# A change to a kernel

A Trainium2 kernel in raw Bass. Each change is traced through the code before it is run; then its result is given, and at the end why.

## The inputs

From the reference program:

~~~python
D_MODEL = 1024
BATCH = 1
SEQ = 512
DEPTH = 2
GRID_W = 64
CTX_LEN = 256
N_MIXERS = 4
GROUP_W = D_MODEL // N_MIXERS
MIX_W = N_MIXERS * GROUP_W
HEAD_DIM = 64
N_FOURIER = GROUP_W // HEAD_DIM
N_DIFF = GROUP_W // HEAD_DIM
DIFF_QK = HEAD_DIM // 2
DIFF_V = HEAD_DIM
N_NA = GROUP_W // HEAD_DIM
NA_KH_MAX = 8
NA_KW = 16
N_GMLP = GROUP_W // HEAD_DIM
CHUNK = 128
D_FF = 2816
CONV_W = 3
ROPE_BASE = 10000.0
Q_BLOCK = 128
EPS = 1e-6
IN_W = GROUP_W + 3 * GROUP_W + 3 * GROUP_W + 2 * GROUP_W
A_HEADS = 8
A_KV_HEADS = 2
A_HEAD_DIM = 64
A_WIDTH = A_HEADS * A_HEAD_DIM
IDX_HEADS = 8
IDX_DIM = 32
TOPK_MAX = 256
ROPE_THETA = 500000.0
ROPE_FRACTION = 4
SC_WIDTH = 512
SC_CONV = 3
RW_HEADS = 8
RW_HEAD_DIM = 64
RW_WIDTH = RW_HEADS * RW_HEAD_DIM
RW_W_LORA = 64
RW_A_LORA = 64
RW_G_LORA = 128
RW_IN = 3 * RW_WIDTH + RW_W_LORA + RW_A_LORA + RW_G_LORA
RW_GN_EPS = 64e-5
N_BRANCH = 3
BRANCH_WIDTH = 512
FFN_CONV = 3
RMS_EPS = 1e-6
POS_OFFSET_MAX = 4096
N_IN = sum(IN_SIZES)
def setup_inputs(seed=0):
    out = dict(first_inputs(seed))
    for name, value in second_inputs(seed + 1).items():
        if name != "x":
            out[name + "_2"] = value
    return out
def setup_inputs(seed=0):
    import zlib
    import numpy as np
    out = dict(_drawn_inputs(seed))
    spreads = {}
    factors = {'g_mix': 4.42,
     'g_ffn': 3.213,
     'diff_qn': 8.0,
     'diff_kn': 8.0,
     'diff_subln': 19.977,
     'na_qn': 8.0,
     'na_kn': 8.0,
     'na_rpb': 44.782,
     'gmlp_norm': 7.207,
     'gmlp_b': 7.324,
     'ffn_conv_b': 3.436,
     'b_gate_2': 7.65,
     'rw_k_k_2': 197.639,
     'rw_ln_w_2': 40.448,
     'rw_ln_b_2': 36.51,
     'norm_ffn_2': 13.396,
     'norm_final_2': 23.195,
     'norm_mix_2': 2.927,
     'rw_r_k_2': 3.626}
    for name, (base, spread) in spreads.items():
        noise = np.random.default_rng([zlib.crc32(name.encode()), seed]).standard_normal(out[name].shape)
        drawn = base * np.exp(spread * noise) if base else spread * noise
        out[name] = jnp.asarray(drawn.astype(out[name].dtype))
    for name, factor in factors.items():
        out[name] = (out[name] * factor).astype(out[name].dtype)
    return out
~~~

## The kernel

This version passes the check below. Parts that the changes do not touch are left out, as marked.

~~~python
from contextlib import ExitStack
import math
import numpy as np
import concourse.bass as bass
from concourse import mybir
F32 = mybir.dt.float32
F32R = mybir.dt.float32r
I32 = mybir.dt.int32
ALU = mybir.AluOpType
ACT = mybir.ActivationFunctionType
AX = mybir.AxisListType.X
MUL, ADD, SUB, MAXO, MINO = ALU.mult, ALU.add, ALU.subtract, ALU.max, ALU.min
P = 128
# ... lines 14 to 34 left out
def constant_columns():
# ... lines 36 to 53 left out
    parts["cos1"] = np.tile(np.cos(ang).T.astype(np.float32), (8, 1))
    sin = np.sin(ang).T.astype(np.float32)
# ... lines 56 to 67 left out
    at, cols = {}, 0
    for k, v in parts.items():
        at[k] = (cols, v.shape[1])
# ... lines 71 to 94 left out
    def up(self, *point):
        self.count += 1
        assert self.value.setdefault(point, self.count) == self.count, point
        return self.sem, 1
    def at(self, *point):
        return self.sem, self.value[point] if Counting.over else self.value.get(point, 0)
# ... lines 101 to 107 left out
    def wait_ge(self, *pairs):
        for sem, value in pairs:
            if self.seen.get(sem.name, 0) < value:
                self.seen[sem.name] = value
                self.e.wait_ge(sem, value)
def program(nc, d):
    ctx = ExitStack()
    with ctx:
# ... lines 116 to 150 left out
        ps = ctx.enter_context(nc.psum_tensor("ps", [P, 8, 512], F32))
# ... lines 152 to 199 left out
        silu_a, mod_a, sq_a, norm_a, h_a, pw_a, lin_a, head_a, loc_a, soft_a, wt_a, pv_a, sub_a, whi_a, split_a, ffn_a, rope_a, idx_a, rw_a, gate_a = (
            signal(n) for n in ("silu_a", "mod_a", "sq_a", "norm_a", "h_a", "pw_a", "lin_a", "head_a", "loc_a", "soft_a", "wt_a", "pv_a", "sub_a",
                                "whi_a", "split_a", "ffn_a", "rope_a", "idx_a", "rw_a", "gate_a"))
        mod_v, lam_v, u_v, hs_v, pw_v, lin_v, head_v, rot_v, loc_v, soft_v, wt_v, sub_v, wlo_v, split_v, res_v, ffn_v, rope_v, idx_v, rw_v, gate_v = (
            signal(n) for n in ("mod_v", "lam_v", "u_v", "hs_v", "pw_v", "lin_v", "head_v", "rot_v", "loc_v", "soft_v", "wt_v", "sub_v",
                                "wlo_v", "split_v", "res_v", "ffn_v", "rope_v", "idx_v", "rw_v", "gate_v"))
# ... lines 206 to 227 left out
        def scalar_squares(e, w, tag, k, segs, buf, nbuf, *ready):
            for i, (x, _, n, _) in enumerate(segs):
                if square_by_act(k, i):
                    s = k * len(segs) + i
                    w.wait_ge(*ready)
# ... lines 233 to 235 left out
        def gpsimd_squares(e, w, tag, k, segs, buf, nbuf, *ready):
            for i, (x, _, n, _) in enumerate(segs):
                if not square_by_act(k, i):
                    s = k * len(segs) + i
                    w.wait_ge(*ready)
# ... lines 241 to 245 left out
        def scalar_sums(e, w, tag, k, segs, buf, nbuf, *ready):
            w.wait_ge(*ready)
# ... lines 248 to 257 left out
        def tensor_sums(e, w, tag, segs, buf, nbuf, *ready):
            for slot, made in ((0, [sq_g.at(tag, "sum", 6)]), (sum_slot(7, nbuf), [sq_a.at(tag, 7, i) for i in range(len(segs))])):
                for i, (_, c, n, _) in enumerate(segs):
                    w.wait_ge(made[i % len(made)], *ready)
                    e.matmul(bank(6 + i)[:, 0:n], C("ones"), buf(slot)[:, c:c + n], start=slot == 0,
                             stop=slot != 0).then_inc(*sum_mm.up(tag, 7 if slot else "first", i))
        def scalar_inverse_root(e, w, tag, segs, r, *ready):
            parts = tag == (0, "mix")
            for i, (_, _, n, _) in enumerate(segs):
                w.wait_ge(sum_mm.at(tag, "all" if parts else 7, len(segs) - 1), *ready)
# ... lines 268 to 409 left out
        def vector_lam(e, w, l):
            lv = lamv[:, 128 * l:128 * l + 128].rearrange("p (a b c) -> p a b c", a=2, b=2)
# ... lines 412 to 415 left out
            e.tensor_tensor(l2, lv[:, :, 0, :], lv[:, :, 1, :], MUL).then_inc(*lam_v.up(l, "prod"))
# ... lines 417 to 489 left out
        Y = ar[:, 0:6144].rearrange("p (j t) -> p j t", j=8)
# ... lines 491 to 734 left out
        def att_units(l):
# ... lines 736 to 738 left out
            for g in range(len(groups) + 1):
                if g < len(groups):
                    out += [(groups[g][0], "diff", hh, *groups[g][1:]) for hh in range(2)]
# ... lines 742 to 750 left out
        def turns_of(l, u, a):
            jt, sort, hh, qi, kind = att_units(l)[u]
            if sort == "diff" and a:
                return []
            return [(range(0, 3), 4), (range(3, 6), 5)] if kind == "lat" else [(range(0, 2), 4 + (hh or a))]
# ... lines 756 to 764 left out
        def weights_to(l, u, a):
            jt, sort, hh, qi, kind = att_units(l)[u]
            before = [x for x in range(u) if att_units(l)[x][1] == sort and has_values(l, x)]
            return WT[sort][a if hh is None else hh], [pv_mm.at(l, before[-1])] if before else []
# ... lines 769 to 841 left out
        def tensor_attend(e, w, l):
# ... lines 843 to 845 left out
            def scores(u):
                jt, sort, hh, qi, kind = units[u]
# ... lines 848 to 856 left out
                for c, d_ in kcols:
                    for a in range(2):
                        r = slice(64 * hh + 32 * a, 64 * hh + 32 * a + 32) if sort == "diff" else slice(64 * a, 64 * a + 64)
# ... lines 860 to 864 left out
            def turn(u, a):
                jt, sort, hh, qi, kind = units[u]
# ... lines 867 to 876 left out
            def values(u):
                jt, sort, hh, qi, kind = units[u]
# ... lines 879 to 962 left out
        def vector_attend(e, w, l):
# ... lines 964 to 966 left out
            def weights(u):
                jt, sort, hh, qi, kind = units[u]
# ... lines 969 to 978 left out
            def bias(u, a):
                jt, sort, hh, qi, kind = units[u]
# ... lines 981 to 1001 left out
            def item(it):
                if it[0] == "stat":
# ... lines 1004 to 1009 left out
                    e.tensor_scalar(rs[:, a:b, :], rs[:, a:b, :], 1 / 64, None, MUL).then_inc(*loc_v.up(l, "mean", a))
# ... lines 1011 to 1018 left out
                if it[0] == "product":
                    j, buf = it[1], sub_buf(l, it[1])
                    y = Y[:, j, 0:buf.shape[1]]
# ... lines 1022 to 1026 left out
                if it[0] == "gm":
# ... lines 1028 to 1035 left out
                    e.tensor_tensor(Y[:, 6 + f, a * 128:b * 128], u, PF[:, 8 + f, a * 128:b * 128], MUL).then_inc(*loc_v.up(l, *it, "y"))
# ... lines 1037 to 1041 left out
                else:
                    e.tensor_copy(Y[:, f, c0:c0 + n], bank(7)[:, 0:n]).then_inc(*loc_v.up(l, *it, "out"))
# ... lines 1044 to 1059 left out
        def scalar_attend(e, w, l):
# ... lines 1061 to 1093 left out
            def mixed(u):
                jt, sort, hh, qi, kind = units[u]
                if has_values(l, u):
                    qc = qi * 128 + (512 if kind == "ctx" else 0)
                    w.wait_ge(pv_mm.at(l, u))
                    e.activation(Y[:, (2 if sort == "diff" else 4) + jt, qc:qc + 128], bank(6)[:, 0:128], ACT.Copy).then_inc(*pv_a.up(l, u))
            def item(it):
                if it[0] == "stat":
                    a, b = it[1][0], it[1][-1] + 1
                    w.wait_ge(loc_v.at(l, "mean", a))
# ... lines 1104 to 1106 left out
                elif it[0] == "sq":
                    j, buf = it[1], sub_buf(l, it[1])
                    w.wait_ge(pv_a.at(l, last_diff(l, j)))
                    e.activation(buf, Y[:, j, 0:buf.shape[1]], ACT.Square).then_inc(*sub_a.up(l, j, "sq"))
# ... lines 1111 to 1200 left out
        VIEWS = [[(j, view, job[3]) for j, job in enumerate(jobs) for view in job[2]] for jobs in JOBS]
# ... lines 1202 to 1249 left out
        def scalar_feed(e, w, L, n, *ready):
            if n < len(VIEWS[L]):
                view, wh, _ = weights_of(L, n)
                w.wait_ge(landed(("fed", L, VIEWS[L][n][0])), *ready)
# ... lines 1254 to 1257 left out
                else:
                    last = len(VIEWS[L - 1]) - 1
                    w.wait_ge(fed.at(L - 1, last if L == 2 else last - (last - n) % 3))
# ... lines 1261 to 1281 left out
        def tensor_fed(e, w, L, n, out, pieces, ready, order=None):
# ... lines 1283 to 1285 left out
            for at, k in enumerate(order or range(K)):
                w.wait_ge(*ready(k))
# ... lines 1288 to 1292 left out
        def tensor_fed_two(e, w, L, n, outs, pieces, high_ready, low_ready_, order=None):
# ... lines 1294 to 1318 left out
        def y_made(l, k):
            last = len(att_units(l)) - 1
            own = {0: [loc_v.at(l, "fp", p, 0, "out") for p in range(2 - l)], 1: [loc_v.at(l, "fp", p, 1, "out") for p in range(2 - l)],
                   2: [sub_v.at(l, 2)], 3: [sub_v.at(l, 3)], 4: [pv_a.at(l, last)], 5: [pv_a.at(l, last)],
                   6: [loc_v.at(l, "gm", 0, c, "y") for c in ([(0, 4), (4, 6)] if l == 0 else [(0, 4)])],
                   7: [loc_v.at(l, "gm", 1, c, "y") for c in ([(0, 4), (4, 6)] if l == 0 else [(0, 4)])]}
            return [*own[k], *own[6], *own[7], pv_a.at(l, last)]
# ... lines 1326 to 1329 left out
        def tensor_out(e, w, l):
            last = len(att_units(l)) - 1
            segs = segs_of(l)
            for jj in range(8):
                if jj >= 3:
                    w.wait_ge(res_v.at(l, "out", jj - 3, len(segs) - 1))
                else:
                    w.wait_ge(*scores_taken(l, last, 0), *scores_taken(l, last, 1), *last_turned(l))
# ... lines 1338 to 1344 left out
            tensor_sums(e, w, (l, "ffn"), segs, sq_buf_y, 5, pv_a.at(l, last), sub_a.at(l, 3, "ln", 1 - l))
        def scalar_out(e, w, l):
# ... lines 1347 to 1349 left out
            for k in Y_ORDER[1:]:
                w.wait_ge(*y_made(l, k))
                e.activation(YH[:, k, 0:n], Y[:, k, 0:n], ACT.Copy).then_inc(*split_a.up(l, "yh", k))
# ... lines 1353 to 1356 left out
        def vector_out(e, w, l):
            n = 768 if l == 0 else 512
            MOD = mods(l)[0]
            for k in Y_ORDER:
                if k == Y_ORDER[0]:
                    w.wait_ge(*y_made(l, k))
                    e.tensor_copy(YH[:, k, 0:n], Y[:, k, 0:n]).then_inc(*split_v.up(l, "yh", k))
# ... lines 1364 to 1366 left out
                e.tensor_tensor(YL[:, k, 0:n], Y[:, k, 0:n], YH[:, k, 0:n].bitcast(F32), SUB).then_inc(*split_v.up(l, "yl", k))
# ... lines 1368 to 1393 left out
        def vector_ffn_norm(e, w, L):
# ... lines 1395 to 1398 left out
            def plain(k):
                for i, (X, c, m, s) in enumerate(segs_of(L)):
# ... lines 1401 to 1403 left out
                    e.scalar_tensor_tensor(out=f_plain(L, k)[:, c:c + m], in0=X[:, k, :], scalar=GF[:, k, s:s + 1] if L < 2 else
# ... lines 1405 to 1549 left out
                        tensor_keep(e, w, 2 * (TURN[L]["up", 0, 0] % 3), 5 if L else 2)
                        tensor_fed_two(e, w, L, n, [ffn_psum(L, "up", 0, j) for j in range(2)], pieces, lambda k: f_high(L, k),
                                       lambda k: f_low(L, k))
# ... lines 1553 to 1556 left out
                        tensor_fed(e, w, L, n + j, ffn_psum(L, "up", x, j), pieces, lambda k: [])
# ... lines 1558 to 1606 left out
        def vector_ffn(e, w, L, beside):
            N = width(L)
            for what, x, n in ffn_steps(L):
                if what == "down":
# ... lines 1611 to 1613 left out
                    for jj in range(8):
                        vector_feed(e, w, L, n + jj + 3)
                        pr = ffn_psum(L, "down", x, jj)
                        for i, (X, c, m, s) in enumerate(segs_of(L)):
                            w.wait_ge(fed.at(L, n + jj))
                            point = (L, "ffn", jj, i) if lastc else (L, "ffn", x, jj, i)
                            if L < 2:
                                e.scalar_tensor_tensor(out=X[:, jj, :], in0=pr[:, c:c + m], scalar=mods(L)[0][:, 40 + jj, s:s + 1],
                                                       in1=X[:, jj, :], op0=MUL, op1=ADD).then_inc(*res_v.up(*point))
                            else:
                                e.tensor_tensor(X[:, jj, :], X[:, jj, :], pr[:, c:c + m], ADD).then_inc(*res_v.up(*point))
                    continue
                for j in range(2):
# ... lines 1627 to 1631 left out
                    for c, m in cols_of(L):
                        last = (c, m) == cols_of(L)[-1]
# ... lines 1634 to 1637 left out
                        for q, (src, a, dst) in enumerate(taps):
                            if q:
                                w.wait_ge(ffn_v.at(L, "tap", x, j, c))
                            e.scalar_tensor_tensor(out=dst, in0=src, scalar=conv_cols(L, ch, a), in1=dst, op0=MUL,
                                                   op1=ADD).then_inc(*(ffn_v.up(L, "tap", x, j, c) if q == 0 else
                                                                       ffn_v.up(L, "conv", x, j) if last else ffn_v.up(L, "seg", x, j)))
# ... lines 1644 to 1817 left out
        def attend2_plan():
# ... lines 1819 to 1821 left out
            rows = [(sc, {2: 1, 4: 2, 6: 3}.get(r, 0), None, 1, rounds.get(r, {}), 0) for r, sc in enumerate(scored)]
            for s in range(19):
                rows.append((None, 0, s if s < 16 else None, 2 if s == 0 else 1 if s < 16 else 0, rounds.get(7 + s, {}), {0: 1, 7: 2, 11: 3}.get(s, 0)))
            out, h, done = [], 0, {1: 0, 2: 0, 3: 0}
            for sc, acc, u, halves, rnd, sel in rows:
# ... lines 1827 to 1852 left out
        def tensor_attend2(e, w, L):
            def index(qi, j):
# ... lines 1855 to 1859 left out
                for r in range(4):
                    rows = slice(32 * r, 32 * r + 32)
                    e.matmul(bank(r)[:, 0:n], QI[rows, j, qi * 128:qi * 128 + 128], KI[rows, 0, 0:n], start=True,
# ... lines 1863 to 1882 left out
            def scores(u):
# ... lines 1884 to 1886 left out
                w.wait_ge(soft_v.at(L, u - 2, "masked") if u >= 2 else idx_a.at(L, "relu", 3, 7))
                for a in range(2):
                    rows = slice(64 * a, 64 * a + 64)
                    mm = e.matmul(scores2(u)[:, a, 0:n], Q[rows, jt, qi * 128:qi * 128 + 128], KK[rows, kv, 0:n], start=True, stop=True)
# ... lines 1891 to 1978 left out
        def vector_attend2(e, w, L):
            def masked(u):
                qi, jt = ATT2[u]
                n, x = 128 * (qi + 1), E2(u)
                mask = MB[:, qi, 0:n].rearrange("p (o c) -> p o c", o=1).to_broadcast([P, 2, n])
                w.wait_ge(qk_mm.at(L, u), idx_v.at(L, "mb", qi))
                w.wait_ge(*([turn_mm.at(L, u - 3, a) for a in range(2)] if u >= 3 else [idx_mm.at(L, "acc", 3)]))
                e.tensor_tensor(x[:, :, 0:n], scores2(u)[:, :, 0:n], mask, ADD).then_inc(*soft_v.up(L, u, "masked"))
                w.wait_ge(soft_v.at(L, u, "masked"))
                if u >= 8:
                    w.wait_ge(soft_a.at(L, u - 8, "exp", 1))
                e.tensor_reduce(stat2(u)[0], x[:, :, 0:n], AX, MINO).then_inc(*soft_v.up(L, u, "least"))
# ... lines 1991 to 2027 left out
            for s, (sc, acc, _, halves, rounds, sel) in enumerate(PLAN2):
                u, t, v = units_at(s)
                before = units_at(s - 1)[0]
                if u is not None:
                    masked(u)
# ... lines 2033 to 2047 left out
                ft, nm = conv_of(x)
                cu, u = conv_bufs(ft)
                if nm == 0:
                    w.wait_ge(idx_a.at(L, "conv", x), idx_a.at(L, "conv", x - 1))
                    e.tensor_tensor(cu, cu, u, MUL).then_inc(*qm_g.up(L, "prod", ft))
                elif nm == 1:
                    y = Y2[:, 4 + ft, :]
                    w.wait_ge(idx_a.at(L, "conv", x), idx_v.at(L, "tap0", ft))
                    e.tensor_tensor(y, y, u, MUL).then_inc(*qm_g.up(L, "yb", ft))
            for s, (sc, acc, _, halves, _, _) in enumerate(PLAN2):
                u, t, v = units_at(s)
                if sc and sc[1] == 0:
                    qi = sc[0]
                    w.wait_ge(*([idx_mm.at(L, "acc", qi - 1)] if qi > 1 else
                                [lin_v.at(L, "wi"), rot_v.at(L, P_VALUES - 1, "out"), rot_v.at(L, P_VALUES - 2, "out")]))
                    e.tensor_tensor(DI, C("ident").rearrange("p (o c) -> p o c", o=1).to_broadcast([P, 8, 128]),
                                    WI[:, qi, :].rearrange("p (h o) -> p h o", o=1).to_broadcast([P, 8, 128]), MUL).then_inc(*qm_g.up(L, "di", qi))
                for y in halves:
                    if y % 2:
                        gated(y // 2)
                    else:
                        gpsimd_feed(e, w, L, F_CONV + 2 + y // 2)
        def attended(L):
            return [pv_a.at(L, len(ATT2) - 1), qm_g.at(L, "yb", 3)]
        LW, LG = C("cos1"), C("sin1")
        omu, oka = tiny[:, 0:14], tiny[:, 14:18]
        def cells(o, n=512):
            return ar[:, B0 + o:B0 + o + n]
        R, KF, VV, KN, AA, LL, GT = (cells(512 * i) for i in range(7))
        GG, BON = [cells(512 * i) for i in (7, 8)], [cells(512 * i) for i in (9, 10)]
        at, bt, kt, rt = (cells(512 * i) for i in range(11, 15))
        def mats(o):
            return cells(o).rearrange("p (z c) -> p z c", z=8)
        def paired(o):
            return cells(o, 1024).rearrange("p (z x c) -> p z x c", z=8, x=2)
        AW, BR = paired(7680), paired(8704)
        atk, W1, btk, RBT = AW[:, :, 0, :], AW[:, :, 1, :], BR[:, :, 0, :], BR[:, :, 1, :]
        ktk, vtk, AT, RKT, XS, Mt, Nt = (mats(9728 + 512 * i) for i in range(7))
        MN = cells(9728 + 512 * 5, 1024).rearrange("p (x z c) -> p z x c", x=2, z=8)
        T2 = cells(13312, 1024).rearrange("p (x z c) -> p x z c", x=2, z=8)
        TM, TTM = T2[:, 0, :, :], T2[:, 1, :, :]
        OFF = cells(14336, 2560).rearrange("p (v z c) -> p v z c", v=5, z=8)
        AKT, EG = Mt, AT
        TLW, TSQ, TLP, TGI, TU, TYT, TYC = ((hcf[:, 512 * i:512 * i + 512] if i < 4 else xcf[:, 512 * i - 2048:512 * i - 1536]) for i in range(7))
        def many(name, n=8):
            return C(name).rearrange("p (o c) -> p o c", o=1).to_broadcast([P, n, 64])
        def by(ap, n=64):
# ... lines 2095 to 2103 stand in the diff
            for again in range(2):
                turn = 0
                for name, n in BACK:
                    turn += n == 2 and turn % 2
                    b = turn % 6
                    at_[name] = (b, sorted({last.get(b + i, (0, "")) for i in range(n)}, key=str))
                    for i in range(n):
                        last[b + i] = (again, name)
                    turn += n
            return {name: (b, [(again - 1, x) for again, x in before]) for name, (b, before) in at_.items()}
        BACK_BANK = back_banks()
        def front_bank(name, pp=1):
            return bank({"k": 4, "r": 5}[name]) if pp == 0 and name in ("k", "r") else bank(FRONT_BANK[name])
        def back_ps(name, n=1):
            b = BACK_BANK[name][0]
            return ps[:, b:b + n, :].rearrange("p b c -> p (b c)")
        def split_ps(name):
            b = BACK_BANK[name][0]
            return ps[:, b:b + 2, 0:256].rearrange("p x (t c) -> p t x c", t=4)
        def back_taken(L, pp, name):
            if name[0] in ("X", "S") or name[:3] == "tok" or name == "W1":
                return [rw_a.at(L, pp, *name) if name[0] == "X" else rw_v.at(L, pp, *name) if name[0] == "S" else rw_a.at(L, pp, name)]
            if name == "MN":
                return [rw_a.at(L, pp, "M"), rw_v.at(L, pp, "N")]
            if name in ("mean", "var"):
# ... lines 2129 to 2136 stand in the diff
                out += back_taken(L, pp + before, x) if pp + before >= 0 else [*attended(L), rw_v.at(L, 0, "K"), rw_v.at(L, 0, "R")]
            return out
        def tensor_finish(e, w, L, pp):
            def free(name):
                return back_free(L, pp + 1, name) if pp < 3 else [rw_v.at(L, pp, "yT")]
            def out(name):
                return back_ps(name) if pp < 3 else bank(0 if name == "mean" else 2)
            w.wait_ge(*free("mean"), rw_v.at(L, pp, "yT"))
            e.matmul(out("mean"), C("b64"), TYT, start=True, stop=True).then_inc(*rw_mm.up(L, pp, "mean"))
            yield 1
            w.wait_ge(*free("var"), rw_a.at(L, pp, "yc"))
            e.matmul(out("var"), C("b64"), TYC, start=True, stop=True).then_inc(*rw_mm.up(L, pp, "var"))
            yield 1
        def scalar_finish(e, w, L, pp):
            w.wait_ge(rw_v.at(L, pp, "yd"), *([rw_v.at(L, pp - 1, "yn")] if pp else []))
            e.activation(TYC, TYT, ACT.Square).then_inc(*rw_a.up(L, pp, "yc"))
            yield 1
            if pp >= 2:
                table(e, LOG_EXP)
            w.wait_ge(rw_mm.at(L, pp, "var"))
            e.activation(TYC, back_ps("var") if pp < 3 else bank(2), ACT.Ln, bias=C("e64")).then_inc(*rw_a.up(L, pp, "ln"))
            w.wait_ge(rw_a.at(L, pp, "ln"))
            e.activation(TYC, TYC, ACT.Exp, scale=-0.5).then_inc(*rw_a.up(L, pp, "rstd"))
            yield 1
        def vector_finish(e, w, L, pp):
            f = 4 * (L - 2) + pp
            w.wait_ge(rw_mm.at(L, pp, "mean"), rw_v.at(L, pp, "yT"))
            e.tensor_tensor(TYT, TYT, back_ps("mean") if pp < 3 else bank(0), SUB).then_inc(*rw_v.up(L, pp, "yd"))
            yield 1
            yield 1
            w.wait_ge(rw_a.at(L, pp, "rstd"))
            e.tensor_tensor(TYT, TYT, TYC, MUL).then_inc(*rw_v.up(L, pp, "yn"))
            w.wait_ge(rw_v.at(L, pp, "yn"))
            e.tensor_scalar(TYT, TYT, vc("rw_ln_w_2", f), vc("rw_ln_b_2", f), MUL, ADD).then_inc(*rw_v.up(L, pp, "yl"))
            yield 1
            w.wait_ge(rw_v.at(L, pp, "yl"))
            e.tensor_tensor(TYT, TYT, BON[pp % 2], ADD).then_inc(*rw_v.up(L, pp, "yb"))
            w.wait_ge(rw_v.at(L, pp, "yb"))
            e.tensor_tensor(Y2[:, 8 + pp, :], TYT, GG[pp % 2], MUL).then_inc(*rw_v.up(L, pp, "o"))
            yield 1
        def interleaved(front, back, last=iter(())):
            for _ in front(0):
                pass
            for pp in range(4):
                b, f = back(pp), front(pp + 1) if pp < 3 else last
                next(b)
                for _ in b:
# ... lines 2184 to 2188 left out
        def tensor_rwkv(e, w, L):
# ... lines 2190 to 2194 left out
            def quarter(q, pp, what):
                n = pair_view(pp, what)
                _, wh, wl = weights_of(F, n)
                w.wait_ge(whi_a.at(F, n), low_ready(F, n))
                for k in (2 * q, 2 * q + 1):
                    for x, (ww, h) in enumerate(((wh, PXH[:, k, :]), (wh, h2_low(k)[1]), (wl, PXH[:, k, :]))):
                        mm = e.matmul(front_bank(what, pp), ww[:, k, :], h, start=k == 0 and x == 0, stop=k == 7 and x == 2)
                if q == 3:
                    mm.then_inc(*fed.up(F, n))
            def front(pp):
                c = pp * 128
                if pp == 0:
                    for q in range(4):
                        quarter(q, 0, "k")
                w.wait_ge(rw_v.at(L, pp - 1, "G") if pp else rw_v.at(L, "lw"), (in_lora, 16 * (L - 1)), rw_a.at(L, "tanh"))
                e.matmul(front_bank("w"), lora[0:64, c:c + 128], LW[0:64, :], start=True, stop=True).then_inc(*rw_mm.up(L, pp, "w"))
                w.wait_ge(rw_v.at(L, pp - 1, "bonus") if pp else rw_v.at(L, "lg"))
                e.matmul(front_bank("a"), lora[64:128, c:c + 128], LW[64:128, :], start=True, stop=True).then_inc(*rw_mm.up(L, pp, "a"))
                yield 1
                for q in range(4) if pp else ():
                    w.wait_ge(rw_a.at(L, pp, "lw"))
                    quarter(q, pp, "k")
                    if q < 3:
                        yield 1
                yield 1
                if pp:
                    w.wait_ge(rw_a.at(L, pp, "AA"))
                for q in range(4):
                    quarter(q, pp, "r")
                    if q == 2 + (pp == 0):
                        w.wait_ge(rw_a.at(L, pp, "AA"), rw_v.at(L, pp, "K"), rw_g.at(L, pp, "sq"))
                        e.matmul(front_bank("sq"), C("b64"), TSQ, start=True, stop=True).then_inc(*rw_mm.up(L, pp, "sq"))
                    if q < 3:
                        yield 1
                yield 1
                w.wait_ge(rw_v.at(L, pp, "sq"))
                for q in range(4):
                    quarter(q, pp, "v")
                    if q < 3:
                        yield 1
                yield 1
                w.wait_ge(rw_v.at(L, pp, "R"), rw_v.at(L, pp, "bon"))
                e.matmul(front_bank("bon"), C("b64"), BON[pp % 2], start=True, stop=True).then_inc(*rw_mm.up(L, pp, "bon"))
                yield 1
                w.wait_ge(rw_v.at(L, pp, "V"), rw_a.at(L, "sig"))
                e.matmul(front_bank("g"), lora[:, 512 + c:512 + c + 128], LG, start=True, stop=True).then_inc(*rw_mm.up(L, pp, "g"))
            def back(pp):
# ... lines 2242 to 2257 stand in the diff
                    for t in range(4):
                        mm = e.transpose(pr[:, t * 128:t * 128 + 128], src[:, t * 128:t * 128 + 128], C("ident"))
                    mm.then_inc(*rw_mm.up(L, pp, name))
                gram("AK", kt, at, kt_)
                yield 1
                fin = tensor_finish(e, w, L, pp - 1) if pp else iter(())
                for lv in range(1, 6):
                    for h in range(2):
                        pr = back_ps(("X", lv, h))
                        w.wait_ge(*back_free(L, pp, ("X", lv, h)), rw_g.at(L, pp, "off", lv) if lv > 1 else rw_v.at(L, pp, "off1"),
# ... lines 2268 to 2274 stand in the diff
                        pr = back_ps("W1")
                        w.wait_ge(*back_free(L, pp, "W1"), rw_v.at(L, pp, "AK"), rw_a.at(L, pp, "tok3"))
                        for t, hh, s in UNITS:
                            z = 2 * t + hh
                            mm = e.matmul(pr[rows(s), z * 64:z * 64 + 64], AKT[rows(s), z, :], vtk[rows(s), z, :], start=True, stop=True)
                        mm.then_inc(*rw_mm.up(L, pp, "W1"))
# ... lines 2281 to 2296 stand in the diff
                        gram("RK", kt, rt)
                    yield 1
                pr = back_ps("MN", 2)
                w.wait_ge(*back_free(L, pp, "MN"), rw_v.at(L, pp, "T", 5, 0), rw_v.at(L, pp, "T", 5, 1), rw_a.at(L, pp, "tok0"), rw_a.at(L, pp, "W1"))
                for t, hh, s in UNITS:
                    z = 2 * t + hh
                    mm = e.matmul(pr[rows(s), z * 128:z * 128 + 128], TTM[rows(s), z, :], AW[rows(s), z, :, :].rearrange("p x c -> p (x c)"),
                                  start=True, stop=True)
                mm.then_inc(*rw_mm.up(L, pp, "MN"))
                yield 1
                pr = back_ps("DP", 2)
                w.wait_ge(*back_free(L, pp, "DP"), rw_a.at(L, pp, "M"), rw_v.at(L, pp, "N"), rw_a.at(L, pp, "tok1"), rw_v.at(L, pp, "RB"))
                for t, hh, s in UNITS:
                    o, z = 512 * s + 128 * t, 2 * t + hh
                    mm = e.matmul(pr[rows(hh), o:o + 128], Mt[rows(s), z, :], BR[rows(s), z, :, :].rearrange("p x c -> p (x c)"),
                                  start=True, stop=True)
                mm.then_inc(*rw_mm.up(L, pp, "DP"))
                pr = back_ps("E", 2)
                w.wait_ge(*back_free(L, pp, "E"), rw_a.at(L, pp, "tok2"))
                for t, hh, s in UNITS:
                    o, z = 512 * s + 64 * t, 2 * t + hh
                    e.matmul(pr[rows(hh), o:o + 64], btk[rows(s), z, :], Nt[rows(s), z, :], start=True, stop=False)
                    mm = e.matmul(pr[rows(hh), o:o + 64], ktk[rows(s), z, :], vtk[rows(s), z, :], start=False, stop=True)
                mm.then_inc(*rw_mm.up(L, pp, "E"))
                yield 1
                for c in range(1, 7):
                    w.wait_ge(*back_free(L, pp, ("S", c)), rw_v.at(L, pp, "DT", 1, 0), rw_v.at(L, pp, "S", c - 1) if c > 1 else rw_v.at(L, pp, "E"))
                    e.matmul(back_ps(("S", c))[:, 0:64], DTB[:, c - 1, :], EG[:, c - 1, :], start=True, stop=True).then_inc(*rw_mm.up(L, pp, "S", c))
                    yield 1
                pr = back_ps("Y", 2)
                w.wait_ge(*back_free(L, pp, "Y"), rw_v.at(L, pp, "RK"))
                for t, hh, s in UNITS:
                    c, z = 512 * s + 64 * t, 2 * t + hh
                    o = pr[rows(hh), c:c + 64]
                    e.matmul(o, vtk[rows(s), z, :], RKT[rows(s), z, :], start=True, stop=False)
                    mm = e.matmul(o, Nt[rows(s), z, :], RBT[rows(s), z, :], start=False, stop=True)
                mm.then_inc(*rw_mm.up(L, pp, "Y"))
                w.wait_ge(*back_free(L, pp, "YS"))
                for c in range(1, 8):
                    w.wait_ge(rw_v.at(L, pp, "S", c - 1) if c > 1 else rw_v.at(L, pp, "E"), rw_v.at(L, pp, "P"))
                    for hh in range(2):
                        mm = e.matmul(back_ps("YS")[rows(hh), c * 64:c * 64 + 64], EG[rows(hh), c - 1, :], rt[rows(hh), c * 64:c * 64 + 64],
                                      start=True, stop=True)
                mm.then_inc(*rw_mm.up(L, pp, "YS"))
            interleaved(front, back, tensor_gates0(e, w, L))
        def scalar_rwkv(e, w, L):
            l = L - 2
            def shifted(name, dst, src, f, *ready):
                w.wait_ge(*ready, rw_v.at(L, "omu"))
# ... lines 2346 to 2362 left out
            def front(pp):
# ... lines 2364 to 2369 left out
                w.wait_ge(rw_mm.at(L, pp, "a"), *([rw_v.at(L, pp - 1, "bt")] if pp else []))
# ... lines 2371 to 2403 left out
            def back(pp):
                w.wait_ge(rw_v.at(L, pp, "L"), *([rw_v.at(L, pp - 1, "yT")] if pp else []))
                e.activation(GT, LL, ACT.Exp, scale=-W0).then_inc(*rw_a.up(L, pp, "GT"))
                for name, o in (("tok0", atk), ("tok1", btk), ("tok2", ktk), ("tok3", vtk)):
                    w.wait_ge(rw_mm.at(L, pp, name))
                    e.activation(o, by(back_ps(name)), ACT.Copy).then_inc(*rw_a.up(L, pp, name))
                yield 1
                fin = scalar_finish(e, w, L, pp - 1) if pp else iter(())
                for lv in range(1, 6):
                    for h in range(2):
                        w.wait_ge(rw_mm.at(L, pp, "X", lv, h))
                        if lv > 1:
                            w.wait_ge(rw_mm.at(L, pp, "T", lv - 1, h))
                        e.activation(XS[:, 4 * h:4 * h + 4, :], by(back_ps(("X", lv, h))[:, 0:256]), ACT.Copy).then_inc(*rw_a.up(L, pp, "X", lv, h))
                    if lv == 1:
                        w.wait_ge(rw_mm.at(L, pp, "W1"))
                        e.activation(W1, by(back_ps("W1")), ACT.Copy).then_inc(*rw_a.up(L, pp, "W1"))
# ... lines 2421 to 2424 left out
                e.activation(MN[:, 0:4, :, :], back_ps("MN").rearrange("p (z x c) -> p z x c", z=4, x=2), ACT.Copy).then_inc(*rw_a.up(L, pp, "M"))
# ... lines 2426 to 2430 left out
        def vector_rwkv(e, w, L):
# ... lines 2432 to 2448 left out
            def front(pp):
# ... lines 2450 to 2459 left out
                e.tensor_tensor(TLP, LL, TLW, SUB).then_inc(*rw_v.up(L, pp, "lp"))
                yield 1
                w.wait_ge(rw_a.at(L, pp, "AA"), rw_v.at(L, "oka"))
                e.tensor_scalar(TU, AA, vc("rw_k_a_2", 4 * l + pp), oka[:, pp:pp + 1], MUL, ADD).then_inc(*rw_v.up(L, pp, "u"))
                yield 1
                yield 1
                yield 1
                if pp:
                    keys(pp)
                yield 1
                mine(L, pp, "u")
                e.tensor_tensor(KF, KF, TU, MUL).then_inc(*rw_v.up(L, pp, "kf"))
                yield 1
                yield 1
                w.wait_ge(rw_mm.at(L, pp, "sq"))
                e.tensor_scalar(TSQ, front_bank("sq"), 64.0, 1e-24, MUL, MAXO).then_inc(*rw_v.up(L, pp, "sq"))
                yield 1
                shifted((L, pp, "R"), R, front_bank("r", pp), pp)
                yield 1
                w.wait_ge(rw_a.at(L, pp, "isq"))
                e.tensor_tensor(KN, KN, TSQ, MUL).then_inc(*rw_v.up(L, pp, "kk"))
                mine(L, pp, "kk")
                w.wait_ge(rw_a.at(L, pp, "gp"), *([rw_mm.at(L, pp - 1, "RK")] if pp else []))
                e.scalar_tensor_tensor(out=at, in0=KN, scalar=-1.0, in1=TLP, op0=MUL, op1=MUL).then_inc(*rw_v.up(L, pp, "at"))
                yield 1
                mine(L, pp, "R")
                e.scalar_tensor_tensor(out=BON[pp % 2], in0=R, scalar=vc("rw_r_k_2", 4 * l + pp), in1=KF, op0=MUL, op1=MUL).then_inc(*rw_v.up(L, pp, "bon"))
                e.tensor_tensor(bt, KN, AA, MUL).then_inc(*rw_v.up(L, pp, "b"))
                mine(L, pp, "b")
                w.wait_ge(rw_a.at(L, pp, "gi"))
                e.tensor_tensor(bt, bt, TGI, MUL).then_inc(*rw_v.up(L, pp, "bt"))
                yield 1
                e.tensor_tensor(kt, KF, TGI, MUL).then_inc(*rw_v.up(L, pp, "kt"))
                yield 1
                shifted((L, pp, "V"), VV, front_bank("v"), 8 + pp)
                yield 1
                w.wait_ge(rw_mm.at(L, pp, "bon"))
                mine(L, pp, "V")
                e.scalar_tensor_tensor(out=BON[pp % 2], in0=front_bank("bon"), scalar=64.0, in1=VV, op0=MUL, op1=MUL).then_inc(*rw_v.up(L, pp, "bonus"))
                yield 1
                w.wait_ge(rw_mm.at(L, pp, "g"))
                e.tensor_copy(GG[pp % 2], front_bank("g")).then_inc(*rw_v.up(L, pp, "G"))
            def back(pp):
                def masked(name, dst, mask, event=None):
                    w.wait_ge(rw_mm.at(L, pp, name))
                    e.tensor_tensor(dst.rearrange("p (t x) c -> p t x c", x=2), split_ps(name),
                                    C(mask).rearrange("p (t x c) -> p t x c", t=1, x=1).to_broadcast([P, 4, 2, 64]), MUL).then_inc(*rw_v.up(L, pp, event or name))
# ... lines 2507 to 2513 stand in the diff
                w.wait_ge(rw_a.at(L, pp, "GT"))
                e.tensor_tensor(rt, R, GT, MUL).then_inc(*rw_v.up(L, pp, "rt"))
                yield 1
                fin = vector_finish(e, w, L, pp - 1) if pp else iter(())
                for lv in range(1, 6):
# ... lines 2519 to 2532 stand in the diff
                    yield 1
                w.wait_ge(rw_mm.at(L, pp, "MN"))
                e.tensor_copy(MN[:, 4:8, :, :], bank(BACK_BANK["MN"][0] + 1).rearrange("p (z x c) -> p z x c", z=4, x=2)).then_inc(*rw_v.up(L, pp, "N"))
                yield 1
                ge = GT.rearrange("p (c x) -> p c x", x=64)[:, :, 63:64]
                w.wait_ge(rw_mm.at(L, pp, "DP"))
                dp = back_ps("DP", 2).rearrange("p (s t x c) -> p t s x c", s=2, t=4, x=2)
                for h in range(2):
                    r = slice(64 * h, 64 * h + 64)
                    for s, t0 in ((1, 0), (0, 1)):
                        c0 = 2 * t0 + s - 1
                        e.tensor_tensor(DTB[r, c0:c0 + 5:2, r], dp[r, t0:t0 + 3, s, 0, :],
                                        C("id2")[r].rearrange("p (t c) -> p t c", t=1).to_broadcast([64, 3, 64]), ADD).then_inc(*rw_v.up(L, pp, "DT", h, s))
                w.wait_ge(rw_mm.at(L, pp, "E"), rw_g.at(L, pp, "off", 5))
                e.tensor_tensor(EG.rearrange("p (t s) c -> p t s c", s=2), split_ps("E"),
                                ge.rearrange("p (t s) x -> p t s x", s=2).to_broadcast([P, 4, 2, 64]), MUL).then_inc(*rw_v.up(L, pp, "E"))
                rt4 = rt.rearrange("p (t s c) -> p t s c", t=4, s=2)
                e.tensor_tensor(rt4, rt4, dp[:, :, :, 1, :], ADD).then_inc(*rw_v.up(L, pp, "P"))
                yield 1
                for c in range(1, 7):
                    w.wait_ge(rw_mm.at(L, pp, "S", c))
                    mine(L, pp, "E")
                    e.scalar_tensor_tensor(out=EG[:, c, :], in0=back_ps(("S", c))[:, 0:64], scalar=GT[:, c * 64 + 63:c * 64 + 64], in1=EG[:, c, :],
                                           op0=MUL, op1=ADD).then_inc(*rw_v.up(L, pp, "S", c))
                    yield 1
                w.wait_ge(rw_mm.at(L, pp, "Y"))
                e.tensor_copy(TYT.rearrange("p (t s c) -> p t s c", t=4, s=2), split_ps("Y")).then_inc(*rw_v.up(L, pp, "y0"))
                w.wait_ge(rw_mm.at(L, pp, "YS"))
                mine(L, pp, "y0")
                e.tensor_tensor(TYT[:, 64:512], TYT[:, 64:512], back_ps("YS")[:, 64:512], ADD).then_inc(*rw_v.up(L, pp, "yT"))
            interleaved(front, back)
        def gpsimd_rwkv(e, w, L):
            F = L
            for n in range(3):
                gpsimd_feed(e, w, F, F_PAIR + n)
            def front(pp):
                for _ in range(5):
                    yield 1
                if pp:
                    gpsimd_feed(e, w, F, pair_view(pp + 1, "k"))
                w.wait_ge(rw_v.at(L, pp, "KN"), *([rw_v.at(L, pp - 1, "kk")] if pp else []))
                e.tensor_tensor(TSQ, KN, KN, MUL).then_inc(*rw_g.up(L, pp, "sq"))
                if pp == 0:
                    gpsimd_feed(e, w, F, pair_view(1, "k"))
                for _ in range(4):
                    yield 1
                gpsimd_feed(e, w, F, pair_view(pp + 1, "r"))
# ... lines 2580 to 2582 left out
            def back(pp):
                w.wait_ge(rw_v.at(L, pp, "TM"))
                e.tensor_tensor(TM, TM, many("id2"), ADD).then_inc(*rw_g.up(L, pp, "TM"))
                w.wait_ge(rw_v.at(L, pp, "AT"))
                for lv in range(2, 6):
                    e.tensor_tensor(OFF[:, lv - 1, :, :], AT, many(f"u{lv}"), MUL).then_inc(*rw_g.up(L, pp, "off", lv))
# ... lines 2589 to 2604 left out
        def back_over(L):
            return rw_v.at(L, 3, "yT")
# ... lines 2607 to 2731 left out
                    e.tensor_tensor(u, u, bank(up_bank(g, c)), MUL).then_inc(*gate_v.up(L, "up", g, c))
# ... lines 2733 to 2752 left out
                    e.tensor_tensor(m, m, gate_to(g, c), ADD).then_inc(*gate_g.up(L, "add", g, c))
# ... lines 2754 to 2863 left out
def arrange(x):
    f = {k: np.asarray(v) for k, v in x.items()}
    out = {}
    def feat(a):
        return np.ascontiguousarray(a.T.reshape(8, P, -1).transpose(1, 0, 2))
# ... lines 2869 to 2874 left out
    out["cond"] = np.stack([f["c"][0].reshape(8, P).T, f["c_ctx"].reshape(8, P).T], 2).reshape(P, 16)
# ... lines 2876 to 2881 left out
    def feats(a):
        return a.reshape(-1, P).T
# ... lines 2884 to 2886 left out
    for n_ in ("diff_qn", "diff_kn", "diff_subln", "na_qn", "na_kn"):
        put(n_, np.tile(f[n_], (1, P // f[n_].shape[1])).T)
# ... lines 2889 to 2902 left out
    out["wrow"] = np.concatenate([f["w_ada"][0][:, 20 * 256:].T, f["w_ada"][1][:, :16 * 256].T]).reshape(-1, P, 1024)
# ... lines 2904 to 2943 left out
~~~

## The check

Each version is built for the chip and then run in the instruction-level simulator with its race detector on. The run must end, and the outputs must be finite and agree with the reference within bounds. A version can fail by a data race, a semaphore race, a deadlock, NaN or inf, wrong values, a read of memory that it has not written, or a refusal by the build. The simulator fills memory that was never written with NaN and refuses most reads of bytes that still belong to an earlier tile. The race detector takes semaphore waits and drains, with what follows from them, as order. Queue order serves between TensorE's matmuls and transposes, except in the row-tile case below; on another engine it does not order a compute instruction's write after an earlier compute instruction's read, whatever the distance. It also counts as data races, when nothing orders them, two engines on one PSUM bank and 32-partition quadrant, reads included; two matmuls from different row tiles of one tiling mode into one bank and quadrant; and two Pool instructions in which different Q7 cores both read or both write the same 16 partitions, the cores being counted from each operand's start partition. A wait on an engine's compute instruction covers its earlier compute instructions. Most reads of SBUF or PSUM bytes last written under another tensor's name are refused, padding included.

## Change 1, to the kernel above

~~~diff
--- before.py
+++ after.py
@@ -2095,9 +2095,10 @@
             return ap.rearrange("p (z c) -> p z c", c=n)
         FRONT_BANK = {"w": 6, "a": 7, "k": 6, "r": 7, "sq": 6, "bon": 7, "v": 6, "g": 6}
         def level(lv, x):
-            return [((x, lv, h), 1) for h in range(2)]
-        BACK = ([("TM", 2), ("AT", 2)] + [(f"tok{i}", 1) for i in range(4)] + [("AK", 2)] + level(1, "X") + [("W1", 1), ("mean", 1)] + level(1, "T")
-                + [("RB", 2), ("RK", 2)] + level(2, "X") + [("var", 1)] + level(2, "T") + [y for lv in range(3, 6) for x in "XT" for y in level(lv, x)]
+            return [((x, lv, h), 1) for h in range(2)] if x == "X" else [((x, lv), 2)]
+        BACK = ([("TM", 2), ("AT", 2), ("ATT", 2)] + [(f"tok{i}", 1) for i in range(4)] + [("AK", 2)] + level(1, "X") + [("W1", 1), ("mean", 1)]
+                + level(1, "T") + [("RB", 2), ("RK", 2)] + level(2, "X") + [("var", 1)] + level(2, "T")
+                + [y for lv in range(3, 6) for x in "XT" for y in level(lv, x)]
                 + [("MN", 2), ("DP", 2), ("E", 2)] + [(("S", c), 1) for c in range(1, 7)] + [("Y", 2), ("YS", 1)])
         def back_banks():
             at_, last, turn = {}, {}, 0
@@ -2129,8 +2130,8 @@
                 if pp == 0:
                     return back_free(L, 0, name)
                 return [rw_a.at(L, pp - 1, "ln") if name == "var" else rw_v.at(L, pp - 1, "yd")]
-            last = {"AT": "TTM0", "DP": "P", "Y": "y0", "YS": "yT"}
-            return [rw_v.at(L, pp, *name) if name[0] == "T" and name != "TM" else rw_v.at(L, pp, last[name] if name in last else name)]
+            last = {"AT": "off1", "ATT": "TTM0", "DP": "P", "Y": "y0", "YS": "yT"}
+            return [rw_v.at(L, pp, *name, 1) if name[0] == "T" and name != "TM" else rw_v.at(L, pp, last[name] if name in last else name)]
         def back_free(L, pp, name):
             out = []
             for before, x in BACK_BANK[name][1]:
@@ -2242,16 +2243,17 @@
                 UNITS = [(t, hh, s) for t in range(4) for hh in range(2) for s in range(2)]
                 def rows(s):
                     return slice(64 * s, 64 * s + 64)
-                def gram(name, a, b, *ready):
+                def gram(name, a, b, *ready, across=0):
                     pr = back_ps(name, 2)
                     w.wait_ge(*back_free(L, pp, name), *ready)
                     for t, hh, s in UNITS:
                         c, o = 128 * t + 64 * s, 512 * hh + 64 * t
-                        mm = e.matmul(pr[rows(s), o:o + 64], a[rows(hh), c:c + 64], b[rows(hh), c:c + 64], start=True, stop=True)
+                        mm = e.matmul(pr[rows(s ^ across), o:o + 64], a[rows(hh), c:c + 64], b[rows(hh), c:c + 64], start=True, stop=True)
                     mm.then_inc(*rw_mm.up(L, pp, name))
                 at_, bt_, kt_, rt_ = (rw_v.at(L, pp, x) for x in ("at", "bt", "kt", "rt"))
-                gram("TM", at, bt, at_, bt_)
-                gram("AT", bt, at)
+                gram("TM", at, bt, at_, bt_, across=1)
+                gram("AT", bt, at, across=1)
+                gram("ATT", bt, at)
                 for name, src, ready in (("tok0", at, at_), ("tok1", bt, bt_), ("tok2", kt, kt_), ("tok3", VV, rw_v.at(L, pp, "V"))):
                     pr = back_ps(name)
                     w.wait_ge(*back_free(L, pp, name), ready)
@@ -2268,7 +2270,7 @@
                                   rw_v.at(L, pp, "T", lv - 1, h) if lv > 1 else rw_g.at(L, pp, "TM"))
                         for z in range(4 * h, 4 * h + 4):
                             for s in range(2):
-                                mm = e.matmul(pr[rows(s), (z % 4) * 64:(z % 4) * 64 + 64], OFF[rows(s), lv - 1, z, :], TM[rows(s), z, :],
+                                mm = e.matmul(pr[rows(s), (z % 4) * 64:(z % 4) * 64 + 64], OFF[rows(1 - s), lv - 1, z, :], TM[rows(1 - s), z, :],
                                               start=True, stop=True)
                         mm.then_inc(*rw_mm.up(L, pp, "X", lv, h))
                     if lv == 1:
@@ -2281,16 +2283,16 @@
                     next(fin, None)
                     yield 1
                     for h in range(2):
-                        pr = back_ps(("T", lv, h))
-                        w.wait_ge(*back_free(L, pp, ("T", lv, h)), rw_a.at(L, pp, "X", lv, h),
+                        pr = back_ps(("T", lv), 2)
+                        w.wait_ge(*back_free(L, pp, ("T", lv)), rw_a.at(L, pp, "X", lv, h),
                                   rw_v.at(L, pp, "T", lv - 1, h) if lv > 1 else rw_v.at(L, pp, "TTM"))
                         for z in range(4 * h, 4 * h + 4):
-                            c = (z % 4) * 64
+                            c = z * 64
                             if lv < 5:
                                 for s in range(2):
-                                    e.matmul(pr[rows(s), c:c + 64], TTM[rows(s), z, :], XS[rows(s), z, :], start=True, stop=True)
+                                    e.matmul(pr[rows(1 - s), c:c + 64], TTM[rows(s), z, :], XS[rows(s), z, :], start=True, stop=True)
                             for s in range(2):
-                                mm = e.matmul(pr[rows(s), 256 + c:256 + c + 64], XS[rows(s), z, :], TTM[rows(s), z, :], start=True, stop=True)
+                                mm = e.matmul(pr[rows(s), 512 + c:512 + c + 64], XS[rows(s), z, :], TTM[rows(s), z, :], start=True, stop=True)
                         mm.then_inc(*rw_mm.up(L, pp, "T", lv, h))
                     if lv == 1:
                         gram("RB", bt, rt, rt_)
@@ -2507,7 +2509,7 @@
                 masked("TM", TM, "l0")
                 masked("AT", AT, "su")
                 masked("AT", OFF[:, 0, :, :], "u1", "off1")
-                masked("AT", TTM, "u0", "TTM0")
+                masked("ATT", TTM, "u0", "TTM0")
                 mine(L, pp, "TTM0")
                 e.tensor_tensor(TTM, TTM, many("id2"), ADD).then_inc(*rw_v.up(L, pp, "TTM"))
                 masked("AK", AKT, "su")
@@ -2519,14 +2521,14 @@
                     next(fin, None)
                     yield 1
                     for h in range(2):
-                        hf, pr = slice(4 * h, 4 * h + 4), back_ps(("T", lv, h))
+                        hf, pr = slice(4 * h, 4 * h + 4), back_ps(("T", lv), 2).rearrange("p (x z c) -> p x z c", x=2, z=8)
                         w.wait_ge(rw_mm.at(L, pp, "T", lv, h))
                         mine(*((L, pp, "T", lv - 1, h) if lv > 1 else (L, pp, "TTM")))
                         if lv < 5:
-                            e.tensor_tensor(T2[:, :, hf, :], T2[:, :, hf, :], pr.rearrange("p (x z c) -> p x z c", x=2, z=4),
+                            e.tensor_tensor(T2[:, :, hf, :], T2[:, :, hf, :], pr[:, :, hf, :],
                                             ADD).then_inc(*rw_v.up(L, pp, "T", lv, h))
                         else:
-                            e.tensor_tensor(TTM[:, hf, :], TTM[:, hf, :], by(pr[:, 256:512]), ADD).then_inc(*rw_v.up(L, pp, "T", lv, h))
+                            e.tensor_tensor(TTM[:, hf, :], TTM[:, hf, :], pr[:, 1, hf, :], ADD).then_inc(*rw_v.up(L, pp, "T", lv, h))
                     if lv == 1:
                         masked("RB", RBT, "iu")
                         masked("RK", RKT, "iu")
~~~

### Trace

1. Hunks in order.
   - `level`, `BACK`: X keeps one bank per half `h`; `("T", lv)` becomes one two-bank entry shared by both halves; a new `ATT` pair is added. All banks of `BACK_BANK` are re-dealt over 0 to 5.
   - `back_taken`: `AT` is freed by `off1`, `ATT` by `TTM0`, and `("T", lv)` by `rw_v` point `T, lv, 1`.
   - `gram`: `across` flips the output partition half. `TM` and `AT` are flipped; the new `ATT` is not.
   - X matmuls: operands come from `rows(1 - s)`, output goes to `rows(s)`.
   - T matmuls: TM part to columns `c = z*64` of the first bank at `rows(1 - s)`, TTM part to `512 + c` at `rows(s)`.
   - Vector: `TTM` is made from `ATT`; the T updates read `pr[:, :, hf, :]` or `pr[:, 1, hf, :]` of the two banks.

2. Bank deal by hand (`turn` rounded up to even for n = 2, b = turn % 6).
   - TM 0-1, AT 2-3, ATT 4-5, tok0..3 0,1,2,3, AK 4-5.
   - X1 0,1; W1 2; mean 3; T1 (turn 16) 4-5; RB 0-1; RK 2-3.
   - X2 4,5; var 0; T2 (turn 25 to 26) 2-3; X3 4,5; T3 0-1; X4 2,3; T4 4-5; X5 0,1; T5 2-3.
   - MN 4-5, DP 0-1, E 2-3, S1..S6 4,5,0,1,2,3, Y 4-5, YS 0.
   Every pair starts even, so none runs past bank 5 into the front's 6 and 7. For pp = 0 the front uses 4 and 5 for "k" and "r"; a first user such as ATT waits on `rw_v.at(L, 0, "K"), rw_v.at(L, 0, "R")` through `back_free`. That holds.

3. Names in `back_taken`. `("T", 1)` has `name[0] == "T"` and gives `rw_v.at(L, pp, "T", 1, 1)`, a point the vector increments. `"TM"` is excluded by `name != "TM"`. `"ATT"[0]` is "A" and goes to `last`. `off1` is the second and last read of AT's banks, since `TTM0` now reads `ATT`. Each name resolves to a point with an increment in the printed code.

4. Do the flipped layouts still multiply matching blocks? TM and AT are stored with block s at `rows(1 - s)`. `OFF` is made elementwise from `AT` (or from its PSUM in `off1`), so it is flipped too. X contracts `OFF[rows(1 - s)]` with `TM[rows(1 - s)]` and lands at `rows(s)`, so XS is unflipped, like `TTM` from `ATT`. T contracts `TTM[rows(s)]` with `XS[rows(s)]` and lands at `rows(1 - s)`, which is TM's layout; the second product lands at `rows(s)`, which is TTM's. The masks' per-partition content is in left-out lines, so whether both 64-row halves are alike is not seen. MN uses only `TTM` and `AW` at `rows(s)`, which are unflipped.

5. Row tiles within one bank and quadrant. In `gram` the row tile is hh and the bank is hh (`512 * hh`), with or without `across`. In X, quadrants of `rows(s)` receive only row tile 1 - s. In T, the first bank at `rows(1 - s)` receives only row tile s, and the second bank at `rows(s)` only row tile s. Hence the split over two banks: in one bank the two products would have mixed row tiles. No row-tile conflict arises inside these groups. Each `start=True` here also stops at once, and it clears bits, not data, so the neighbouring half's columns survive.

6. Can tensor and vector be in one T bank together? Trip lv = 1, banks 4-5.
   - Tensor h = 0: z = 0..3, c = 0..192, so it writes columns 0:256 of banks 4 and 5, all four quadrants, then `mm.then_inc(*rw_mm.up(L, pp, "T", lv, h))`.
   - Vector h = 0: `w.wait_ge(rw_mm.at(L, pp, "T", lv, h))`, then it reads `pr[:, :, hf, :]`, columns 0:256 of banks 4 and 5, and increments `rw_v` point T,1,0.
   - Tensor h = 1: z = 4..7, c = 256..448, so it writes columns 256:512 of the same banks 4 and 5.
   Bytes are disjoint, but the bank and all quadrants are the same. Before the change `("T", 1, 0)` and `("T", 1, 1)` had a bank each, so this meeting could not happen.

7. Is tensor h = 1 held until vector h = 0 has read? Its waits are:
   - `back_free(L, pp, ("T", lv))`: for T1 the earlier user of banks 4-5 is AK, so `rw_v` point AK, before the T updates;
   - `rw_a.at(L, pp, "X", lv, h)` with h = 1: scalar's copy of X, which waits on `rw_mm` X,1,1 and comes after no vector T,1,0;
   - `rw_v.at(L, pp, "TTM")`: earlier than both updates on the vector queue.
   None names or implies T,1,0. In fact both X halves are issued before the T loop, so the h = 1 matmuls may start as soon as h = 0's are issued, exactly when the vector's read is released.

8. Middle trip lv = 3, banks 0-1: `back_free` gives the earlier users (var in bank 0 through `ln` or pp's own point, RB's `RBT` read), `rw_a` X,3,1 and `rw_v` T,2,1. Scalar's X,3,1 additionally waits on `rw_mm` T,2,1, not on `rw_v` T,3,0. Unordered again. Last trip lv = 5, banks 2-3: tensor writes only the second bank, 3, and vector h = 0 reads `pr[:, 1, hf, :]` there; the waits are `rw_a` X,5,1 and `rw_v` T,4,1. Unordered as well.

9. Does anything excuse it? The Trainium skill's PSUM page says a TensorE write and a VectorE read in one bank and quadrant collide even at disjoint columns, and that the hardware neither stalls nor arbitrates. The check counts two engines on one bank and quadrant as a data race. The reverse order, vector h = 0 after tensor h = 1, is also not imposed: vector waits only on the h = 0 point.

10. Remaining places. Deadlock: X2 in banks 4 and 5 waits on `rw_v` T,1,1, which vector reaches after `rw_mm` T,1,1, issued earlier on tensor; RB in 0-1 waits on scalar's X1 copies, already ahead. No cycle is seen. Operands: SBUF inputs, one PSUM input per vector op, fp32; legal.

11. Forecast: the unordered pair in steps 6 to 8 exists on every trip of lv from the first pair on, independent of timing luck, and precedes any value comparison. Unseen mask lines could only matter for values later. A data race on the T banks, tensor's h = 1 write against vector's h = 0 read, should be reported first.

Verdict before the run: it fails with a data race (chance of passing: 4 in 100).

### Result

The version failed with a data race.

~~~text
PsumBankConflict: PSUM bank conflict (core 0): DVE READ(ps) and the earlier PE WRITE(ps) both use PSUM bank 4, partitions 0-31, and nothing orders them: the earlier instruction is PE instruction #9835 and engine DVE is only synchronized with PE instructions through #9821.
Prior Instruction I-12957 :  PE Matmult out=[dt.float32@ps_set+2496:[[4096, 64], [1, 64]]] in=[dt.float32@ar_set+1591232:[[24576, 64], [1, 64]], dt.float32@ar_set+1593280:[[24576, 64], [1, 64]]] start_tensor_calc=True stop_tensor_calc=True tile_size=(64, 64) tile_position=(64, 0) 
Current Instruction I-28003 : DVE TensorTensor wait:S[s_rw_v]>=26 out=[dt.float32@ar_set+19456:[[24576, 128], [512, 2], [1, 256]]] in=[dt.float32@ar_set+19456:[[24576, 128], [512, 2], [1, 256]], dt.float32@ps_set+2048:[[4096, 128], [512, 2], [1, 256]]] op=AluOpType.add  update:S[s_rw_v]++1
~~~

## Trying a fix

Steps 6 and 7 found it: PE #9835 writes ps+2496, column 448 of bank 4 (h = 1, z = 7, s = 1), while DVE reads from ps+2048, synchronized only through #9821, the last h = 0 matmul. DVE's h = 0 read must wait for both halves.

~~~diff
--- before.py
+++ after.py
@@ -2523,5 +2523,5 @@
                     for h in range(2):
                         hf, pr = slice(4 * h, 4 * h + 4), back_ps(("T", lv), 2).rearrange("p (x z c) -> p x z c", x=2, z=8)
-                        w.wait_ge(rw_mm.at(L, pp, "T", lv, h))
+                        w.wait_ge(rw_mm.at(L, pp, "T", lv, 1))
                         mine(*((L, pp, "T", lv - 1, h) if lv > 1 else (L, pp, "TTM")))
                         if lv < 5:
~~~

Both T updates now follow the last T matmul of their level, so no vector read meets a tensor write; the next user of the banks waits on `T, lv, 1`. Tensor's h = 1 group needs scalar's X copy and the previous level's update, never `T, lv, 0`, so no cycle forms. No count or bank moves. The remaining risk is a second fault that the first hid, such as a mask in the left-out lines that differs between the flipped 64-row halves. Chance of passing: 86 in 100.

The patched version passed the check.

The run confirms that one changed wait cures the race on the T banks and that the flipped layouts give correct values; the patched version was not run on a chip. It keeps the whole change and gives up the overlap of vector's h = 0 update with tensor's h = 1 matmuls. The cause's "must wait for both halves" is too strong: tensor's h = 1 group could instead wait for `rw_v` point T,lv,0 (not run).

## Why change 1 failed

The deciding rule is that two engines may not be in one PSUM bank and quadrant unordered, even on disjoint bytes; it stands in the check and in the Trainium skill's PSUM page. Before the change each half of T had a bank of its own, which kept h = 1's write away from h = 0's read. A chip is exposed too: that page reports `PSUM_COLLISION` and wrong reads when such accesses overlap (not run).

The trace in hindsight. Steps 6 to 8 decided it, and they hold: the halves share a pair of banks on every level, and no wait orders tensor's h = 1 write after vector's h = 0 read. Step 4 rested its mask doubt on left-out lines; the patched version keeps the flipped layout and passes, which settles that doubt for the simulator. It also keeps step 2's deal of banks and ends, so step 10's finding of no cycle is borne out there, with the vector's h = 0 wait moved to a later point. No second fault showed.

To carry over. When two halves that were in separate PSUM banks are merged into one pair, check that a wait orders the second half's matmuls and the other engine's read of the first half, one way or the other, even though their columns are disjoint.
